# A change to a kernel

A Trainium2 kernel in raw Bass. Each change is traced through the code before it is run; then its result is given, and at the end why.

## The inputs

From the reference program:

~~~python
D_MODEL = 2048
BATCH = 1
SEQ = 256
DEPTH = 2
CHUNK = 64
N_MIXERS = 2
POOL_WINDOWS = (2, 4, 8, 16)
N_POOL_GROUPS = len(POOL_WINDOWS)
POOL_GROUP_DIM = D_MODEL // N_POOL_GROUPS
HGRN_EXPAND = 128
HGRN_HEADS = D_MODEL // HGRN_EXPAND
HGRN_DK = HGRN_EXPAND
HGRN_DV = D_MODEL // HGRN_HEADS
D_FF = -(-8 * D_MODEL // (3 * 256)) * 256
N_MOD = 6
EPS = 1e-6
kernel_name = 'hybrid_pool_hgrn2_adaln_trunk'
_drawn_inputs = setup_inputs
def setup_inputs(seed: int = 0) -> dict:
    key = jax.random.key(seed)
    ks = jax.random.split(key, 16)
    n_pool = (DEPTH + 1) // 2
    n_hgrn = DEPTH // 2
    D, G = D_MODEL, POOL_GROUP_DIM
    nrm = jax.random.normal
    f32 = jnp.float32
    return {
        'x': nrm(ks[0], (BATCH, SEQ, D), f32),
        'c': nrm(ks[1], (BATCH, D), f32),
        'norm_mix_gain': 1.0 + 0.02 * nrm(ks[2], (DEPTH, D), f32),
        'norm_ffn_gain': 1.0 + 0.02 * nrm(ks[3], (DEPTH, D), f32),
        'w_ada': 0.5 * D ** -0.5 * nrm(ks[4], (DEPTH, D, N_MOD * D), f32),
        'b_ada': 0.02 * nrm(ks[5], (DEPTH, N_MOD * D), f32),
        'pool_w': G ** -0.5 * nrm(ks[6], (n_pool, N_POOL_GROUPS, G, G), f32),
        'pool_scale': 1.0 + 0.02 * nrm(ks[7], (n_pool, D), f32),
        'hgrn_w_in': D ** -0.5 * nrm(ks[8], (n_hgrn, D, 4 * D), f32),
        'hgrn_w_out': D ** -0.5 * nrm(ks[9], (n_hgrn, D, D), f32),
        'hgrn_norm_gain': 1.0 + 0.02 * nrm(ks[10], (n_hgrn, D), f32),
        'hgrn_lb': 1.0 + 0.1 * nrm(ks[11], (DEPTH, D), f32),
        'w_ffn_in': D ** -0.5 * nrm(ks[12], (DEPTH, D, 2 * D_FF), f32),
        'w_ffn_out': D_FF ** -0.5 * nrm(ks[13], (DEPTH, D_FF, D), f32),
        'final_gain': 1.0 + 0.02 * nrm(ks[14], (D,), f32),
    }
def setup_inputs(seed=0):
    import zlib
    import numpy as np
    out = dict(_drawn_inputs(seed))
    spreads = {}
    factors = {'norm_mix_gain': 5.737,
     'norm_ffn_gain': 6.68,
     'pool_scale': 8.0,
     'hgrn_norm_gain': 8.0,
     'hgrn_lb': 3.54,
     'final_gain': 2.781}
    for name, (base, spread) in spreads.items():
        noise = np.random.default_rng([zlib.crc32(name.encode()), seed]).standard_normal(out[name].shape)
        drawn = base * np.exp(spread * noise) if base else spread * noise
        out[name] = __import__('jax').numpy.asarray(drawn.astype(out[name].dtype))
    for name, factor in factors.items():
        out[name] = (out[name] * factor).astype(out[name].dtype)
    return out
~~~

## The kernel

This version passes the check below. Parts that the changes do not touch are left out, as marked.

~~~python
from contextlib import ExitStack
import numpy as np
import concourse.bass as bass
from concourse import mybir
F32 = mybir.dt.float32
F32R = mybir.dt.float32r
BF16 = mybir.dt.bfloat16
ALU = mybir.AluOpType
ACT = mybir.ActivationFunctionType
AXX = mybir.AxisListType.X
P = 128
CH = 512
EPS = 1e-6
WINDOWS = (2, 4, 8, 16)
# ... lines 15 to 24 left out
def due(step, n, first, last):
    return [k for k in range(n) if first + k * (last - first + 1) // n == step]
def build(nc, x, c, norm_mix_gain, norm_ffn_gain, w_ada, b_ada, pool_w, pool_scale, hgrn_w_in,
          hgrn_w_out, hgrn_norm_gain, hgrn_lb, w_ffn_in, w_ffn_out, final_gain, out):
    D = x.shape[2]
    TB = x.shape[1] // P
    S = TB * P
    KD = D // P
    NCH = D // CH
# ... lines 34 to 36 left out
    HG = CH // P
    HALF = KD // 2
    NL = 3 + len(LEVELS)
    UW = 2 * CH
    UB = UW // P
# ... lines 42 to 48 stand in the diff
    TURN = 5
    HID = TURN + 8
    UPD = 16
    SUM = 3
    LA, LD = 7, 5
# ... lines 54 to 69 left out
    FFN_IN = [HALF] * (4 * NA) + [KD] * (2 * (NF - NA))
    STEPS = [HG] * NCH + FFN_IN + [KF] * NCH + [KD] * (5 * NCH) + FFN_IN + [KF] * NCH
    START = [sum(STEPS[:n]) for n in range(len(STEPS) + 1)]
    def pairs_through(chunk):
        return (START[chunk + 1] + (WFIRST if chunk == C_WOUT else 0)) // 2
    A0, H0, W0, A1, OUT1 = (START[n] for n in (C_A0, C_H, C_WOUT, C_A1, C_OUT1))
# ... lines 76 to 82 stand in the diff
              ((1, SC_M, 1), OUT0 + 14, OUT0 + 68, None), ((0, G_F, 1), OUT0 + 76, OUT0 + 132, OUT0 + 144),
              ((1, SH_F, 0), H0 + 24, H0 + 72, None), ((1, SC_F, 0), H0 + 82, H0 + 130, None),
              ((1, G_M, 0), H0 + 140, H0 + 188, None), ((1, G_M, 1), H0 + 200, H0 + 248, W0 + 47),
              ((1, SH_F, 1), A1 + 2, A1 + 50, None), ((1, SC_F, 1), A1 + 56, A1 + 106, A1 + 116),
              ((1, G_F, 0), OUT1 - 116, OUT1 - 60, None), ((1, G_F, 1), OUT1 + 46, OUT1 + 84, OUT1 + 110)]
    UNITS = HEAD + [b[0] for b in BEHIND]
    SPAN = {len(HEAD) + n: b[1:3] for n, b in enumerate(BEHIND)}
    TAKE = {len(HEAD) + n: b[3] or b[2] + SUM + 8 for n, b in enumerate(BEHIND)}
    UNIT = {u: n for n, u in enumerate(UNITS)}
# ... lines 92 to 98 stand in the diff
    def is_gate(u):
        return UNITS[u][1] in (G_M, G_F)
    ctx = ExitStack()
    with ctx:
        def sb(name, shape, dt=F32, where=ctx):
            return where.enter_context(nc.sbuf_tensor(name, shape, dt))
        def sem(name):
            return ctx.enter_context(nc.semaphore(name))
        ones = sb("ones", [P, P])
        cols = sb("cols", [P, P])
        cond = sb("cond", [P, KD])
        mod = sb("mod", [P, 2, 2 * KD])
        gain = sb("gain", [P, KD])
        zero = sb("zero", [P, KD])
# ... lines 113 to 118 left out
        bias = sb("bias", [97, CH])
        FILL = 192
        sb("fill", [P, FILL], mybir.dt.uint8)
        xs = sb("xs", [P, TB, D])
# ... lines 123 to 127 left out
        ada = sb("ada", [P, ADA, UW])
        acc = sb("acc", [P, UW])
        feat = sb("feat", [P, 2, 2, S])
        gate = sb("gate", [P, 2, CH])
# ... lines 132 to 138 stand in the diff
            edge = sb("edge", [P, HG, PAD], where=pooling)
            inv = sb("inv", [P, PAD], where=pooling)
            lbt = sb("lbt", [P, 4, KD], where=pooling)
            rows = sb("rows", [P, P], where=pooling)
            ada_head = sb("ada_head", [P, ADA_HEAD - ADA, UW], where=pooling)
        with ExitStack() as partial:
            part_gate = sb("part_gate", [P, NF, TB, CH], where=partial)
            part_value = sb("part_value", [P, NA, TB, CH], where=partial)
        with ExitStack() as hgrn:
            fT = sb("fT", [P, HG, S], where=hgrn)
            kT = sb("kT", [P, HG, S], where=hgrn)
            bT = sb("bT", [P, HG, S], where=hgrn)
            qT = sb("qT", [P, HG, S], where=hgrn)
            dec = sb("dec", [P, 2, HG, S], where=hgrn)
            kdec = sb("kdec", [P, 2, HG, S], where=hgrn)
            qdec = sb("qdec", [P, 2, HG, P], where=hgrn)
            sdiag = sb("sdiag", [P, HG, TB, P], where=hgrn)
            scross = sb("scross", [P, HG, P], where=hgrn)
            smask = sb("smask", [P, HG * TB, P // 2], where=hgrn)
            vt = sb("vt", [P, TB, CH], where=hgrn)
            sg = sb("sg", [P, TB, CH], where=hgrn)
            og = sb("og", [P, TB, D], where=hgrn)
            keep = sb("keep", [P, HG * S], BF16, where=hgrn)
            masks = sb("masks", [P, len(LEVELS), P // 2], where=hgrn)
        g_hi = sb("g_hi", [P, KF, S], F32R)
        g_lo = sb("g_lo", [P, KF, S], F32R)
        ident = sb("ident", [P, P])
        junk = sb("junk", [P, CH], BF16)
        def bank_use(half, i, what, j=0):
            order = ["f", "q", "s"] + [("l", k) for k in range(NL - 2) if k % 2 == half]
            if i == NCH - 1:
                order = ["f", "q", "s"]
                steps = [(at, ("l", k)) for k, at in enumerate(LEVEL[i]) if k % 2 == half]
                steps += [(at, ("t", k)) for k, at in enumerate(TURN_OUT)]
                order += [x for _, x in sorted(steps)]
            order += ["o", ("t", NCH - 1)]
            return USES_BEFORE[half] + i * (4 + (NL - 2) // 2) + order.index((what, j) if what in "lt" else what) + 1
# ... lines 176 to 180 left out
        small = [ctx.enter_context(nc.psum_tensor(f"small{i}", [P, CH], F32)) for i in range(2)]
        modp = ctx.enter_context(nc.psum_tensor("modp", [P, 2, CH], F32))
        C_GMIX, C_GFFN, C_HGAIN, C_LB = KD, 3 * KD, 5 * KD, 6 * KD
        raw_loaded = [sem(f"raw_loaded{i}") for i in range(RAW)]
        ada_loaded = [sem(f"ada_loaded{i}") for i in range(ADA_HEAD)]
        ada_free = [sem(f"ada_free{i}") for i in range(ADA_HEAD)]
        params_loaded = sem("params_loaded")
        x_loaded = sem("x_loaded")
# ... lines 189 to 194 stand in the diff
        hgrn_consts = sem("hgrn_consts")
        w_used = sem("w_used")
        unit_reduced = sem("unit_reduced")
        small_full = [sem(f"small_full{i}") for i in range(2)]
        hi_ready = sem("hi_ready")
        unit_taken = sem("unit_taken")
# ... lines 201 to 212 left out
        unit_summed = sem("unit_summed")
# ... lines 214 to 243 left out
        def ada_buffer(slot):
            return ada[:, slot] if slot < ADA else ada_head[:, slot - ADA]
        def ada_arrived(eng, n):
            slot, before = ada_slot(n)
            eng.wait_ge(ada_loaded[slot], 16 * (before + 1))
        def ada_used(eng, n):
            slot, before = ada_slot(n)
            eng.wait_ge(ada_free[slot], before + 1)
        def unit_buffer(u):
            return feat_acc if u < len(HEAD) and u % 2 else acc[:, :]
        def buffer_uses(u):
            return u - 1 if u < len(HEAD) else max(u, len(HEAD) - 1) if u > len(HEAD) else len(HEAD) - 1
        block = ctx.enter_context(nc.Block())
        @block.sync
        def _(sp):
            t = Tally()
            def load_w(src):
                n = t.get("raw")
                slot = n % RAW
                if n >= RAW:
                    sp.wait_ge(lo_ready, n - RAW + 1)
                sp.dma_start(raw[:, slot], src.rearrange("(a p) n -> p a n", p=P)).then_inc(raw_loaded[slot], 16)
                t.tick("raw")
            def load_ada():
# ... lines 268 to 280 stand in the diff
                sp.dma_start(ada_buffer(slot), w_ada[layer, k * P:(k + 1) * P, at:at + UW]).then_inc(ada_loaded[slot], 16)
                t.tick("ada")
            def load_unit(first=0, last=KD):
                for _ in range(first, last):
                    load_ada()
            def load_chunk(src, at, first, n, loaded=0):
                for s in range(n):
                    if s % 2 == 0 and s >= loaded:
                        k = first + s
                        load_w(src[k * P:(k + 2) * P, at:at + CH])
                    for span in SPAN.values():
                        for _ in due(t.get("step"), KD, *span):
                            load_ada()
                    t.tick("step")
            at = 0
            for src in (c, norm_mix_gain, norm_ffn_gain, hgrn_norm_gain, hgrn_lb):
# ... lines 297 to 310 stand in the diff
            sp.dma_start(pscale[:, :, :].rearrange("p a n -> p (a n)"),
                         pool_scale[0:1, :].to_broadcast([P, D])).then_inc(pscale_loaded, 16)
            load_unit()
            load_unit()
            load_unit(0, 10)
            for s in range(0, AHEAD, 2):
                load_w(w_ffn_in[0, s * P:(s + 2) * P, 0:CH])
            load_unit(10, KD)
            def load_ffn_in(layer):
                for part in range(2):
                    for j in range(NA):
                        for o in range(2):
                            load_chunk(w_ffn_in[layer], o * F + j * CH, part * HALF, HALF, 0 if layer or part or j or o else AHEAD)
                for j in range(NA, NF):
                    for o in range(2):
                        load_chunk(w_ffn_in[layer], o * F + j * CH, 0, KD)
# ... lines 327 to 329 left out
            load_chunk(hgrn_w_in[0], D, 0, KD)
            load_chunk(hgrn_w_in[0], 0, 0, KD)
            for i in range(NCH):
                load_chunk(hgrn_w_in[0], i * CH + 2 * D, 0, KD)
                load_chunk(hgrn_w_in[0], i * CH + 3 * D, 0, KD)
                if i + 1 < NCH:
                    load_chunk(hgrn_w_in[0], i * CH + (D + CH), 0, KD)
                    load_chunk(hgrn_w_in[0], i * CH + CH, 0, KD)
            for first, n in ((0, WFIRST), (WFIRST, HG)):
                for half in range(2):
                    load_chunk(hgrn_w_out[0], half * CH, first, n)
# ... lines 341 to 345 left out
            assert t.get("ada") == KD * len(UNITS)
            for slot in range(2):
                ada_used(sp, t.get("ada") - ADA + slot)
            sp.dma_start(fgain, final_gain.rearrange("(a n) -> a n", a=1).to_broadcast([P, D])).then_inc(fgain_loaded, 16)
            for tb in range(TB):
                sp.wait_ge(y_ready, tb + 1)
                sp.dma_start(out[0, tb * P:(tb + 1) * P, :], xs[:, tb]).then_inc(stored, 16)
            sp.wait_ge(stored, 16 * TB)
# ... lines 354 to 356 left out
        def _(pool):
            pool.memset(ident[:, :], 0.0).then_inc(consts, 1)
            pool.memset(ones[:, :], 1.0).then_inc(consts, 1)
            pool.memset(zero[:, :], 0.0).then_inc(consts, 1)
# ... lines 361 to 364 left out
            pool.affine_select(out=ident[:, :], in_=ident[:, :], compare_op=ALU.not_equal, fill=1.0,
# ... lines 366 to 372 left out
            for j, h in enumerate(LEVELS):
# ... lines 374 to 377 left out
            for j, h in enumerate(LEVELS):
# ... lines 379 to 382 left out
        def _(pe):
# ... lines 384 to 390 left out
            def segment(chunk, hi, lo, first, n, after=None, before=None, begin=True, end=True):
# ... lines 392 to 394 left out
                for s in range(n):
                    if before is not None:
                        before(s)
                    g, k = t.get("step"), first + s
                    slot = g // 2 % SPL
                    wh, wl = w_hi[:, slot, g % 2], w_lo[:, slot, g % 2]
                    if g % 2 == 0:
                        pe.wait_ge(lo_ready, g // 2 + 1)
                    for tb in range(TB):
                        ts = slice(tb * P, (tb + 1) * P)
                        o = prod[par][:, tb]
                        pe.matmul(o, hi[:, k, ts], wh, start=(begin and s == 0), stop=False)
                        pe.matmul(o, hi[:, k, ts], wl, start=False, stop=False)
                        mm = pe.matmul(o, lo[:, k, ts], wh, start=False, stop=(end and s == n - 1))
                    if g % 2:
                        mm.then_inc(w_used, 1)
# ... lines 411 to 413 left out
                    for u, (_, last) in SPAN.items():
                        if g == last + SUM:
                            reduce_unit(u)
            def product(hi, lo, first=0, after=None, before=None):
                chunk = t.get("chunk")
                segment(chunk, hi, lo, first, STEPS[chunk], after, before)
                t.tick("chunk")
            def h_product(after=None, before=None, first=0):
# ... lines 422 to 462 stand in the diff
                    mm = pe.matmul(modp[:, o], ones[:, :], a[:, o * CH:(o + 1) * CH], start=not begun, stop=True)
                mm.then_inc(unit_reduced, 1)
            def turn(block_of):
                for half in range(2):
                    bank(half)
                    for j in range(2):
                        for tb in range(TB):
                            o = (j * TB + tb) * P
                            mm = pe.transpose(small[half][:, o:o + P], block_of(tb, 2 * half + j), ident[:, :])
                    filled(mm, half)
            def turn_tok():
                turn(lambda tb, b: tok[:, tb, b * P:(b + 1) * P])
            def turn_normalised():
                t.tick("tok")
                pe.wait_ge(tok_ready, t.get("tok"))
                turn_tok()
# ... lines 479 to 481 left out
            def features(k):
                if k == 0:
                    turn_normalised()
                if k % HG == 0 and k // HG + 1 < NCH:
                    turn_normalised()
                if k % 2 == 0:
                    t.tick("h")
                    pe.wait_ge(h_ready, t.get("h"))
            pe.wait_ge(consts, N_CONSTS)
# ... lines 491 to 520 stand in the diff
                        turn_normalised()
                        if layer:
                            turn_normalised()
                    if s % 2 == 0:
                        t.tick("h")
                        pe.wait_ge(h_ready, t.get("h"))
                def second_features(_):
                    if t.get("step") - 1 in (FEATURES_B[layer] + 2, FEATURES_B[layer] + 10):
                        turn_normalised()
# ... lines 530 to 535 left out
                for j in range(NF):
                    def turn_before(s):
                        if s == TURN:
                            if j <= NA:
                                pe.wait_ge(hidden_ready, layer * NA + j)
                                turn_tok()
                            else:
                                turn_hidden(C_B[layer] + 2 * j - 1)
                    h_product(turn_before if j else None, None if j else second_half, HALF if j < NA else 0)
                    h_product(None, None, HALF if j < NA else 0)
# ... lines 546 to 559 left out
            def turn_heads(i, what, block_of, j=0):
                for half in range(2):
                    use = bank_use(half, i, what, j)
                    bank_of(half, use)
                    for b in range(2):
                        for tb in range(TB):
                            o = (b * TB + tb) * P
                            mm = pe.transpose(small[half][:, o:o + P], block_of(tb, 2 * half + b), ident[:, :])
                    mm.then_inc(small_full[half], 1)
            def self_scores(i, k):
# ... lines 570 to 573 left out
                for hd in (2 * k, 2 * k + 1):
                    for blk in range(TB):
                        o = ((hd % 2) * TB + blk) * P
                        ts = slice(blk * P, (blk + 1) * P)
                        mm = pe.matmul(small[k][:, o:o + P], kT[:, hd, ts], qT[:, hd, ts], start=True, stop=True)
                mm.then_inc(small_full[k], 1)
            def level_scores(i, j):
# ... lines 581 to 583 left out
                for hd in range(HG):
                    if j == 0:
                        mm = pe.matmul(small[b][:, hd * P:(hd + 1) * P], kdec[:, b, hd, 0:P], qdec[:, b, hd, :],
                                       start=True, stop=True)
                        continue
                    for blk in range(TB):
                        o = (hd * TB + blk) * H
                        mm = pe.matmul(small[b][:, o:o + H], kdec[:, b, hd, blk * P:(blk + 1) * P],
                                       qdec[:, b, hd, blk * H:(blk + 1) * H], start=True, stop=True)
                mm.then_inc(small_full[b], 1)
            def output(i):
                pe.wait_ge(s_ready, i + 1)
                evacuated(pe, C_H + 4 * i + 2)
                for tb in range(TB):
                    bank_of(tb, bank_use(tb, i, "o"))
                    for hd in range(HG):
# ... lines 600 to 602 left out
                        mm = pe.matmul(small[tb][:, hs], sdiag[:, hd, tb], vt[:, tb, hs], start=(tb == 0), stop=True)
                    mm.then_inc(small_full[tb], 1)
# ... lines 605 to 646 left out
        def _(act):
            t = Tally()
            def hi():
                n = t.get("pair")
                r, slot = n % RAW, n % SPL
                act.wait_ge(raw_loaded[r], 16 * (n // RAW + 1))
                if n >= SPL:
                    act.wait_ge(w_used, n - SPL + 1)
                act.activation(w_hi[:, slot], raw[:, r], ACT.Copy).then_inc(hi_ready, 1)
                t.tick("pair")
# ... lines 657 to 659 left out
            def chunk(before=None, done=0):
                for k in range(STEPS[t.get("chunk")]):
                    for u, at in TAKE.items():
                        if t.get("step") == at:
                            take_unit(u)
                    if before is not None:
                        before(k)
                    if k >= done and k % 2 == 0:
                        hi()
                    t.tick("step")
                t.tick("chunk")
            def take_unit(u):
                layer, section, half = UNITS[u]
                act.wait_ge(unit_reduced, u + 1)
                if is_gate(u):
                    earlier = sum(is_gate(v) for v in range(u))
                    if earlier:
                        act.wait_ge(x_updated, 2 * earlier)
                    act.activation(gate[:, :, :], modp[:, :, :], ACT.Copy).then_inc(unit_taken, 1)
                    return
                at = (KD if section in (SC_M, SC_F) else 0) + half * UB
                act.activation(mod[:, 0 if section < SH_F else 1, at:at + UB], modp[:, 0, 0:UB], ACT.Copy).then_inc(unit_taken, 1)
# ... lines 682 to 692 left out
            def sqrt_table():
                if t.get("table"):
                    act.wait_ge(table_ready, t.get("table"))
                act.activation(spare[:, :], zero[:, 0:1], ACT.Sqrt).then_inc(table_ready, 1)
# ... lines 697 to 704 left out
            def modulate(gains, shifts, n, into=None):
                for half in range(2):
# ... lines 707 to 709 left out
                    for j in range(2):
                        k = n * HG + 2 * half + j
                        dst = feat[:, half, j] if into is None else into[:, 2 * half + j, PAD:]
                        ins = act.activation(dst, small[half][:, j * S:(j + 1) * S], ACT.Identity,
                                             bias=shifts[:, k:k + 1], scale=gains[:, k:k + 1])
# ... lines 715 to 725 left out
                act.activation(dst, prod[chunk_at % 2][:, :, :], func).then_inc(prod_free[chunk_at % 2], 1)
            act.wait_ge(cols_ready, 1)
            act.activation(cond[:, :], cols[:, 0:KD], ACT.Silu).then_inc(cond_ready, 1)
            act.wait_ge(lb_max, 3)
# ... lines 730 to 736 stand in the diff
            take_unit(0)
            act.wait_ge(x_loaded, 16 * TB)
            for n in range(NCH):
                square(n)
            root()
# ... lines 742 to 756 stand in the diff
            for _ in range(HG):
                hi()
            square_updated(0)
            square_updated(1)
            take_unit(5)
# ... lines 762 to 765 left out
            take_unit(6)
# ... lines 767 to 769 left out
            take_unit(7)
# ... lines 771 to 774 left out
            def ffn_in(layer):
                base_a, base_b, second = C_A[layer], C_B[layer], FEATURES_B[layer]
                shifts = mod[:, 1, 0:KD]
                def part_of(chunk_at):
                    j, o = (chunk_at - base_a) // 2, chunk_at % 2
                    return (part_value if o else part_gate)[:, j]
                for c2 in range(2 * NA):
                    def in_a(k):
                        if c2 == 0 and k == 0:
                            act.wait_ge(gain_ready, 6 if layer else 3)
                            modulate(gain, shifts, 0)
                            modulate(gain, shifts, 1)
                        if t.get("step") == second + 8:
                            act.wait_ge(gain_ready, 7 if layer else 4)
                            modulate(gain, shifts, 2)
                        if t.get("step") == second + 16:
                            modulate(gain, shifts, 3)
# ... lines 792 to 794 left out
                for j in range(NF):
# ... lines 796 to 798 left out
                    def in_value(k):
                        if j and k in (HID - HALF, HID - HALF + 1):
                            take_hidden(j - 1, k - HID + HALF)
# ... lines 802 to 809 left out
            def ffn_out(layer):
# ... lines 811 to 817 left out
                if layer == 0:
# ... lines 819 to 835 left out
            def modulate_output(n):
                for half in range(2):
                    act.wait_ge(small_full[half], bank_use(half, NCH - 1, "t", n))
                    act.wait_ge(h_ready, t.get("h") - 1)
                    for j in range(2):
                        k = n * HG + 2 * half + j
                        ins = act.activation(feat[:, half, j], small[half][:, j * S:(j + 1) * S], ACT.Identity,
                                             bias=zero[:, k:k + 1], scale=cols[:, C_HGAIN + k:C_HGAIN + k + 1])
                    ins.then_inc(small_free[half], 1)
                    t.tick("h")
            def recurrence(_):
                for i in range(NCH):
# ... lines 848 to 864 left out
                    if i == NCH - 1 and at - 1 - LA in TURN_OUT:
                        modulate_output(TURN_OUT.index(at - 1 - LA))
# ... lines 867 to 879 left out
            for _ in range(4 * NCH - 1):
                chunk(recurrence)
            def in_wout(k):
                recurrence(k)
                for n, at in enumerate(WUPDATE):
# ... lines 885 to 897 left out
        def _(dve):
            t = Tally()
            def lo():
                n = t.get("pair")
                r, slot = n % RAW, n % SPL
                dve.wait_ge(hi_ready, n + 1)
                dve.tensor_tensor(w_lo[:, slot], raw[:, r], w_hi[:, slot], ALU.subtract).then_inc(lo_ready, 1)
                t.tick("pair")
            def ahead():
                for _ in range(AHEAD // 2):
                    lo()
            def chunk(after=None, done=0, before=None):
                for k in range(STEPS[t.get("chunk")]):
                    if before is not None:
                        before(k)
                    if k >= done and k % 2 == 0:
                        lo()
                    if after is not None:
                        after(k)
                    for span in SPAN.values():
                        for _ in due(t.get("step"), KD, *span):
                            fold()
                    t.tick("step")
                t.tick("chunk")
            def fold():
                u = t.get("unit")
                first, last = folded(u)
                k = first + t.get("folds")
                n = u * KD + k
                slot, _ = ada_slot(n)
                a = unit_buffer(u)
# ... lines 929 to 934 stand in the diff
                    ada_used(dve, n - 1)
                    ins = dve.scalar_tensor_tensor(a, ada_buffer(slot), cond[:, k:k + 1], a, ALU.mult, ALU.add)
# ... lines 937 to 948 stand in the diff
                for _ in range(n):
                    fold()
            def norm_root():
                dve.wait_ge(squared, t.get("sq"))
                dve.tensor_reduce(rstd[:, :], ssq[:, :, :], AXX, ALU.add).then_inc(var_step, 1)
                t.tick("var")
                dve.wait_ge(var_step, t.get("var"))
                dve.tensor_scalar(rstd[:, :], rstd[:, :], 1.0 / D, EPS, ALU.mult, ALU.add).then_inc(var_step, 1)
# ... lines 957 to 960 left out
            def gains_of(gains, branch, first, n, unit):
                dve.wait_ge(unit_taken, unit + 1)
                dve.scalar_tensor_tensor(gain[:, first:first + n], mod[:, branch, KD + first:KD + first + n], 1.0,
                                         cols[:, gains + first:gains + first + n], ALU.add, ALU.mult).then_inc(gain_ready, 1)
            def norm_prepare(gains, branch, unit):
                gains_of(gains, branch, 0, KD, unit)
                norm_root()
            def normalise(n, turned=0):
                if n == 0:
                    dve.wait_ge(rstd_ready, t.get("norm"))
                if t.get("small1") + turned:
                    dve.wait_ge(small_full[1], t.get("small1") + turned)
                if t.get("upd"):
                    dve.wait_ge(x_updated, t.get("upd"))
                for tb in range(TB):
                    ins = dve.tensor_scalar(tok[:, tb], xs[:, tb, n * CH:(n + 1) * CH], rstd[:, tb:tb + 1], None, ALU.mult)
                ins.then_inc(tok_ready, 1)
# ... lines 978 to 987 left out
            def features(k):
                if k == 0:
                    normalise(0)
                    for n in range(2):
                        normalise(n + 1, 1)
                        split_feat(n)
                if k % HG == 0 and k // HG >= 2:
                    if k // HG + 1 < NCH:
                        normalise(k // HG + 1, 1)
                    split_feat(k // HG)
            def update(chunk_at, at, gates, unit):
                par = chunk_at % 2
                multiplied(dve, chunk_at)
                dve.wait_ge(unit_taken, unit + 1)
# ... lines 1002 to 1008 left out
                dve.tensor_tensor(xc, xc, tok[:, :, :], ALU.add).then_inc(x_updated, 1)
# ... lines 1010 to 1022 left out
            dve.tensor_tensor(lbt[:, 0], lbt[:, 2], lbt[:, 3], ALU.add).then_inc(lb_ready, 1)
# ... lines 1024 to 1029 left out
            dve.tensor_tensor(lbt[:, 0], lbt[:, 2], lbt[:, 3], ALU.add).then_inc(lb_ready, 1)
# ... lines 1031 to 1033 left out
            dve.tensor_scalar(upper[:, :], lower[:, :], -1.0, 1.0, ALU.mult, ALU.add).then_inc(lb_ready, 1)
            dve.wait_ge(cond_ready, 1)
            t.tick("sq", NCH * TB)
            def pool_group(n, w, between):
                src, span, lo_end = padded, 1, 1
                def done(ins):
                    ins.then_inc(pool_step, 1)
                    t.tick("pool")
                    between()
                    dve.wait_ge(pool_step, t.get("pool"))
                t.tick("small0")
                t.tick("small1")
                dve.wait_ge(small_free[0], t.get("small0"))
                dve.wait_ge(small_free[1], t.get("small1"))
                while span < w:
                    dst = win[0] if src is not win[0] else win[1]
                    done(dve.tensor_tensor(dst[:, :, lo_end:], src[:, :, lo_end:],
                                           src[:, :, lo_end - span:PAD + S - span], ALU.add))
                    src, span = dst, 2 * span
                    lo_end += span
                h = padded[:, :, PAD:]
                done(dve.scalar_tensor_tensor(diff[:, :, :], src[:, :, PAD:], 1.0 / w, h, ALU.mult, ALU.subtract))
                done(dve.tensor_tensor(edge[:, :, 0:w], src[:, :, PAD:PAD + w],
                                       inv[:, 0:w].unsqueeze(1).to_broadcast([P, HG, w]), ALU.mult))
                done(dve.tensor_tensor(diff[:, :, 0:w], edge[:, :, 0:w], h[:, :, 0:w], ALU.subtract))
                split_h(diff[:, :, :], n * HG, HG).then_inc(h_ready, 2)
            def pool_update(n):
                dve.wait_ge(pscale_loaded, 16)
                dve.wait_ge(unit_taken, 5 + n // 2)
                dve.tensor_tensor(pscale[:, n], pscale[:, n], gate[:, n % 2], ALU.mult).then_inc(pscale_ready, 1)
                dve.wait_ge(pscale_ready, n + 1)
# ... lines 1065 to 1115 stand in the diff
                dve.tensor_tensor(tok[:, :, :], tok[:, :, :], prod[1][:, :, :], ALU.mult).then_inc(prod_free[1], 1)
            def low_hidden(j, half):
                t.tick(f"small{half}")
                t.tick("hid")
# ... lines 1120 to 1123 left out
            def ffn_in(layer):
                base_b, second = C_B[layer], FEATURES_B[layer]
                def in_a(_):
                    g = t.get("step")
                    if g == second:
                        gains_of(C_GFFN + layer * KD, 1, HALF, HALF, UNIT[(layer, SC_F, 1)])
                        normalise(2)
                    if g == second + 8:
                        normalise(3, 1)
# ... lines 1133 to 1135 left out
                def first_half(k):
                    if k == 0:
                        if layer:
                            normalise(0)
                        normalise(1, 1)
# ... lines 1141 to 1144 left out
                def add_gate(j):
# ... lines 1146 to 1148 left out
                    dve.tensor_tensor(tok[:, :, :], prod[0][:, :, :], part_gate[:, j], ALU.add).then_inc(prod_free[0], 1)
                def add_value(j):
                    multiplied(dve, base_b + 2 * j + 1)
                    pv = part_value[:, j]
                    dve.tensor_tensor(pv, prod[1][:, :, :], pv, ALU.add).then_inc(prod_free[1], 1)
                    dve.wait_ge(silu_ready, layer * NA + j + 1)
                    evacuated(dve, base_b + 2 * j + 1)
                    dve.tensor_tensor(tok[:, :, :], tok[:, :, :], pv, ALU.mult).then_inc(hidden_ready, 1)
                for j in range(NF):
# ... lines 1158 to 1163 left out
                    def in_value(k):
                        if j < NA and k == LD - 1:
                            add_gate(j)
                        if j and k in (HID - HALF, HID - HALF + 1):
                            low_hidden(j - 1, k - HID + HALF)
# ... lines 1169 to 1171 left out
            def ffn_out(layer):
                base = C_OUT1 if layer else C_OUT0
                for n in range(NCH):
                    def in_out(k):
                        if n == 0 and k == LD - 1:
                            take_value(C_B[layer], NF - 1)
                        if n == 0 and k in (HID, HID + 1):
                            low_hidden(NF - 1, k - HID)
                        if n and k == UPD:
                            update(base + n - 1, n - 1, gate[:, (n - 1) % 2], UNIT[(layer, G_F, (n - 1) // 2)])
                    chunk(in_out)
                if layer == 0:
                    ahead()
                update(base + NCH - 1, NCH - 1, gate[:, 1], UNIT[(layer, G_F, 1)])
# ... lines 1186 to 1198 left out
            def cumulate(i):
                dve.wait_ge(log_ready, i + 1)
                dve.tensor_tensor_scan(bT[:, :, :].rearrange("p a s -> p (a s)"), keep[:, :],
                                       dec[:, 1].rearrange("p a s -> p (a s)"), 0.0, ALU.mult, ALU.add).then_inc(b_ready, 1)
# ... lines 1203 to 1229 left out
            def self_scores(i, k):
                dve.wait_ge(small_full[k], bank_use(k, i, "s"))
                dve.tensor_tensor(sdiag[:, 2 * k:2 * k + 2].rearrange("p a b s -> p (a b) s"),
                                  small[k][:, :].rearrange("p (n s) -> p n s", s=P),
                                  ident[:, :].unsqueeze(1).to_broadcast([P, 2 * TB, P]), ALU.mult).then_inc(small_free[k], 1)
            def level_scores(i, j):
# ... lines 1236 to 1252 left out
                dve.tensor_tensor(target, target, smask[:, :, :].rearrange("p n s -> p (n s)").rearrange("p (n h) -> p n h", h=h),
                                  ALU.add).then_inc(s_ready if j == NL - 3 else s_masked, 1)
            def output_norm(i):
                dve.wait_ge(osq_ready, TB * (i + 1))
                dve.tensor_reduce(hn[:, :, :].rearrange("p a b -> p (a b)"),
                                  sq.rearrange("p a (b s) -> p (a b) s", s=P), AXX, ALU.add).then_inc(ovar_step, 1)
                dve.wait_ge(ovar_step, 2 * i + 1)
                dve.tensor_scalar(hn[:, :, :], hn[:, :, :], 1.0 / P, EPS, ALU.mult, ALU.add).then_inc(ovar_step, 1)
# ... lines 1261 to 1344 left out
~~~

## The check

Each version is built for the chip and then run in the instruction-level simulator with its race detector on. The run must end, and the outputs must be finite and agree with the reference within bounds. A version can fail by a data race, a semaphore race, a deadlock, NaN or inf, wrong values, a read of memory that it has not written, or a refusal by the build. The simulator fills memory that was never written with NaN and refuses most reads of bytes that still belong to an earlier tile.

## Change 1, to the kernel above

~~~diff
--- before.py
+++ after.py
@@ -42,7 +42,7 @@
     RAW = 4
     SPL = 4
     ADA, ADA_HEAD = 4, 16
-    PE_FOLDS, PE_COLUMNS = 8, 4
+    PE_GATE, PE_ROWS = 10, 7
     AHEAD = 4
     NA = 9
     EVAC = 7
@@ -76,7 +76,7 @@
     OUT0 = START[C_OUT0]
     FEATURES_B = (A0 + 118, A1 + 118)
     SH_M, SC_M, G_M, SH_F, SC_F, G_F = range(6)
-    HEAD = [(0, SH_M, 0), (0, SC_M, 0), (0, SH_M, 1), (0, SC_M, 1), (0, G_M, 0), (0, G_M, 1), (0, SH_F, 0), (0, SC_F, 0)]
+    HEAD = [(0, SC_M, 0), (0, SH_M, 0), (0, SC_M, 1), (0, SH_M, 1), (0, G_M, 0), (0, G_M, 1), (0, SC_F, 0), (0, SH_F, 0)]
     BEHIND = [((0, SH_F, 1), A0 + 2, A0 + 50, None), ((0, SC_F, 1), A0 + 56, A0 + 106, A0 + 116),
               ((0, G_F, 0), A0 + 118, A0 + 172, None), ((1, SH_M, 0), A0 + 180, A0 + 234, None),
               ((1, SH_M, 1), A0 + 242, A0 + 296, None), ((1, SC_M, 0), A0 + 304, OUT0 + 6, None),
@@ -92,7 +92,16 @@
     def folded(u):
         if u >= len(HEAD):
             return 0, KD
-        return (PE_FOLDS, KD) if is_gate(u) else (0, KD - PE_COLUMNS)
+        return PE_GATE if is_gate(u) else PE_ROWS, KD
+    def in_columns(u):
+        return u < len(HEAD) and not is_gate(u)
+    def columns_before(u):
+        return sum(in_columns(v) for v in range(u))
+    def rows_before(u):
+        return u - columns_before(u)
+    def bias_column(u):
+        _, section, half = UNITS[u]
+        return (SH_M, SC_M, SH_F, SC_F).index(section) * KD + half * UB
     def ada_slot(n):
         head = len(HEAD) * KD
         return (n % ADA_HEAD, n // ADA_HEAD) if n < head else (n % ADA, head // ADA_HEAD + (n - head) // ADA)
@@ -132,7 +141,8 @@
         tok = sb("tok", [P, TB, CH])
         with ExitStack() as pooling:
             pscale = sb("pscale", [P, NCH, CH], where=pooling)
-            cond_rows = sb("cond_rows", [P, PE_FOLDS, P], where=pooling)
+            cond_rows = sb("cond_rows", [P, PE_GATE, P], where=pooling)
+            brows = sb("brows", [4 * KD, P], where=pooling)
             padded = sb("padded", [P, HG, PAD + S], where=pooling)
             win = [sb(f"win{i}", [P, HG, PAD + S], where=pooling) for i in range(2)]
             diff = sb("diff", [P, HG, S], where=pooling)
@@ -189,6 +199,8 @@
         bias_loaded = [sem(f"bias_loaded{i}") for i in range(2)]
         pscale_loaded = sem("pscale_loaded")
         rows_ready = sem("rows_ready")
+        brows_loaded = sem("brows_loaded")
+        row_added = sem("row_added")
         fgain_loaded = sem("fgain_loaded")
         stored = sem("stored")
         consts = sem("consts")
@@ -268,13 +280,14 @@
                 u, k = t.get("ada") // KD, t.get("ada") % KD
                 layer, section, half = UNITS[u]
                 at = section * D + half * UW
-                if k == ADA:
-                    if u > 1:
-                        sp.wait_ge(unit_summed, 2 * (u - 1))
+                if k == ADA and not in_columns(u):
+                    n = rows_before(u)
+                    if n > 1:
+                        sp.wait_ge(unit_summed, 2 * (n - 1))
                     for r in range(2):
-                        row = 64 * (u % 2) + 32 * r
+                        row = 64 * (n % 2) + 32 * r
                         sp.dma_start(bias[row:row + 1, :],
-                                     b_ada[layer:layer + 1, at + r * CH:at + (r + 1) * CH]).then_inc(bias_loaded[u % 2], 16)
+                                     b_ada[layer:layer + 1, at + r * CH:at + (r + 1) * CH]).then_inc(bias_loaded[n % 2], 16)
                 slot, before = ada_slot(t.get("ada"))
                 if before:
                     sp.wait_ge(ada_free[slot], before)
@@ -297,14 +310,18 @@
                 n = src.shape[0] * KD
                 sp.dma_start(rows[at:at + n, :], src.rearrange("l (k p) -> (l k) p", p=P)).then_inc(params_loaded, 16)
                 at += n
-            load_unit()
+            load_unit(0, ADA)
+            for n, section in enumerate((SH_M, SH_F)):
+                sp.dma_start(brows[2 * n * KD:2 * (n + 1) * KD, :],
+                             b_ada[0, section * D:(section + 2) * D].rearrange("(k p) -> k p", p=P)).then_inc(brows_loaded, 16)
+            load_unit(ADA, KD)
             for tb in range(TB):
                 sp.dma_start(xs[:, tb], x[0, tb * P:(tb + 1) * P, :]).then_inc(x_loaded, 16)
             load_unit()
             load_unit()
             load_chunk(pool_w[0, 0], 0, 0, HG)
+            load_unit()
             load_chunk(pool_w[0, 1], 0, 0, HG)
-            load_unit()
             load_unit()
             load_chunk(pool_w[0, 2], 0, 0, HG)
             load_chunk(pool_w[0, 3], 0, 0, HG)
@@ -422,41 +439,33 @@
                 product(h_hi, h_lo, first, after, before)
             def multiply_loads(u):
                 pe.wait_ge(unit_taken, u)
-                for k in range(PE_FOLDS):
+                n_rows, _ = folded(u)
+                for k in range(n_rows):
                     n = u * KD + k
                     slot, _ = ada_slot(n)
                     ada_arrived(pe, n)
                     for o in range(2):
-                        mm = pe.matmul(modp[:, o], cond_rows[:, k], ada_buffer(slot)[:, o * CH:(o + 1) * CH], start=(k == 0), stop=False)
-                    mm.then_inc(ada_free[slot], 1)
-            def multiply_columns(u, last):
-                for k in range(KD - PE_COLUMNS, KD):
-                    n = u * KD + k
-                    slot, _ = ada_slot(n)
-                    ada_arrived(pe, n)
-                    for j in range(UB):
-                        mm = pe.matmul(modp[:, 0, j:j + 1], ada_buffer(slot)[:, j * P:(j + 1) * P], cond[:, k:k + 1], start=False,
-                                       stop=(last and k == KD - 1 and j == UB - 1))
+                        mm = pe.matmul(modp[:, o], cond_rows[:, k], ada_buffer(slot)[:, o * CH:(o + 1) * CH], start=(k == 0),
+                                       stop=(in_columns(u) and k == n_rows - 1))
                     mm.then_inc(ada_free[slot], 1)
             def sum_columns(u, first, last):
-                pe.wait_ge(unit_summed, 2 * (u + 1))
                 a = unit_buffer(u)
                 for j in range(UB):
                     mm = pe.matmul(modp[:, 0, j:j + 1], a[:, j * P:(j + 1) * P], ones[:, 0:1], start=first, stop=(first or (last and j == UB - 1)))
                 mm.then_inc(unit_reduced, 1)
-            def head_unit(u):
-                if u:
-                    pe.wait_ge(unit_taken, u)
-                pe.matmul(modp[:, 0, 0:UB], ones[:, :], zero[:, 0:UB], start=True, stop=False)
-                multiply_columns(u, False)
+            def head_columns(u):
+                pe.wait_ge(row_added, columns_before(u) + 1)
+                b = bias_column(u)
+                pe.matmul(modp[:, 0, 0:UB], brows[:, :], ident[0:4 * KD, b:b + UB], start=True, stop=False)
+                ada_used(pe, u * KD + KD - 1)
                 sum_columns(u, False, True)
             def reduce_unit(u):
+                pe.wait_ge(unit_summed, 2 * (rows_before(u) + 1))
                 if not is_gate(u):
                     pe.wait_ge(unit_taken, u)
                     sum_columns(u, True, True)
                     return
                 a, begun = unit_buffer(u), u < len(HEAD)
-                pe.wait_ge(unit_summed, 2 * (u + 1))
                 if not begun:
                     pe.wait_ge(unit_taken, u)
                 for o in range(2):
@@ -491,30 +500,37 @@
             pe.wait_ge(params_loaded, 16 * 5)
             filled(pe.transpose(small[0][:, 0:P], rows[:, :], ident[:, :]), 0)
             pe.wait_ge(cond_ready, 1)
-            head_unit(0)
-            turn_normalised()
-            head_unit(1)
-            turn_normalised()
-            head_unit(2)
-            turn_normalised()
-            head_unit(3)
-            turn_normalised()
             pe.wait_ge(rows_ready, 1)
+            pe.wait_ge(brows_loaded, 16 * 2)
             def pool_product(n):
                 t.tick("h", 2)
                 pe.wait_ge(h_ready, t.get("h"))
                 h_product(first=n * HG)
+            multiply_loads(0)
+            head_columns(0)
+            multiply_loads(1)
+            turn_normalised()
+            head_columns(1)
+            multiply_loads(2)
+            turn_normalised()
+            head_columns(2)
+            multiply_loads(3)
+            turn_normalised()
+            pool_product(0)
+            head_columns(3)
             multiply_loads(4)
-            pool_product(0)
+            turn_normalised()
             pool_product(1)
             reduce_unit(4)
             multiply_loads(5)
             pool_product(2)
             pool_product(3)
             reduce_unit(5)
+            multiply_loads(6)
             turn_normalised()
-            head_unit(6)
-            head_unit(7)
+            head_columns(6)
+            multiply_loads(7)
+            head_columns(7)
             def ffn_in(layer):
                 def first_half(s):
                     if s == 0:
@@ -730,7 +746,7 @@
             act.activation(lbt[:, 2:4], lbt[:, 2:4], ACT.Exp).then_inc(lb_exp, 1)
             act.wait_ge(consts, N_CONSTS)
             act.wait_ge(cond_ready, 1)
-            for k in range(PE_FOLDS):
+            for k in range(PE_GATE):
                 rows_k = act.activation(cond_rows[:, k], ones[:, :], ACT.Identity, bias=zero[:, 0:1], scale=cond[:, k:k + 1])
             rows_k.then_inc(rows_ready, 1)
             t.tick("small0")
@@ -742,15 +758,17 @@
             take_unit(1)
             act.wait_ge(gain_ready, 1)
             modulate(gain, mod[:, 0, 0:KD], 0, padded)
-            take_unit(2)
             act.wait_ge(h_ready, 2)
             modulate(gain, mod[:, 0, 0:KD], 1, padded)
-            for _ in range(HG):
-                hi()
+            take_unit(2)
+            hi()
+            hi()
             take_unit(3)
             act.wait_ge(gain_ready, 2)
             act.wait_ge(h_ready, 4)
             modulate(gain, mod[:, 0, 0:KD], 2, padded)
+            hi()
+            hi()
             act.wait_ge(h_ready, 6)
             modulate(gain, mod[:, 0, 0:KD], 3, padded)
             take_unit(4)
@@ -929,6 +947,12 @@
                 if k == first and buffer_uses(u) > 0:
                     dve.wait_ge(unit_reduced, buffer_uses(u))
                 ada_arrived(dve, n)
+                if in_columns(u) and k == last - 1:
+                    ada_used(dve, n - 1)
+                    ada_used(dve, u * KD + first - 1)
+                    row = a[0:1, :].rearrange("p (a n) -> p a n", a=2)
+                    dve.tensor_tensor(row, row, modp[0:1, :, :], ALU.add).then_inc(row_added, 1)
+                    dve.wait_ge(row_added, columns_before(u) + 1)
                 if k == first:
                     ins = dve.tensor_scalar(a, ada_buffer(slot), cond[:, k:k + 1], None, ALU.mult)
                 else:
@@ -937,12 +961,14 @@
                 ins.then_inc(ada_free[slot], 1)
                 t.tick("folds")
                 if k == last - 1:
-                    ada_used(dve, n)
-                    dve.wait_ge(bias_loaded[u % 2], 32 * (u // 2 + 1))
-                    for r in range(2):
-                        row = 64 * (u % 2) + 32 * r
-                        b = a[row:row + 1, r * CH:(r + 1) * CH]
-                        dve.tensor_tensor(b, b, bias[row:row + 1, :], ALU.add).then_inc(unit_summed, 1)
+                    if not in_columns(u):
+                        ada_used(dve, n)
+                        at = rows_before(u)
+                        dve.wait_ge(bias_loaded[at % 2], 32 * (at // 2 + 1))
+                        for r in range(2):
+                            row = 64 * (at % 2) + 32 * r
+                            b = a[row:row + 1, r * CH:(r + 1) * CH]
+                            dve.tensor_tensor(b, b, bias[row:row + 1, :], ALU.add).then_inc(unit_summed, 1)
                     t.tick("unit")
                     t.n["folds"] = 0
             def folds(n):
@@ -1065,51 +1091,51 @@
                 update(n, n, pscale[:, n], 4 + n // 2)
             def nothing():
                 pass
-            folds(KD - PE_COLUMNS)
-            folds(6)
+            folds(KD - PE_ROWS)
+            folds(1)
             norm_root()
-            folds(3)
+            gains_of(C_GMIX, 0, 0, HALF, 0)
+            folds(2)
             normalise(0)
-            folds(3)
+            folds(4)
+            normalise(1, 1)
+            folds(2)
             dve.wait_ge(consts, N_CONSTS)
-            folds(3)
-            gains_of(C_GMIX, 0, 0, HALF, 1)
-            normalise(1, 1)
-            folds(1)
             pool_group(0, WINDOWS[0], fold)
+            normalise(2, 1)
+            folds(5)
+            gains_of(C_GMIX, 0, HALF, HALF, 2)
+            pool_group(1, WINDOWS[1], nothing)
+            lo()
+            lo()
+            folds(5)
+            normalise(3, 1)
             folds(4)
-            folds(2)
-            normalise(2, 1)
-            folds(1)
-            pool_group(1, WINDOWS[1], fold)
-            folds(4)
-            gains_of(C_GMIX, 0, HALF, HALF, 3)
-            normalise(3, 1)
-            for _ in range(HG):
-                lo()
             pool_group(2, WINDOWS[2], nothing)
-            pool_group(3, WINDOWS[3], fold)
-            folds(KD - PE_FOLDS - 7)
+            lo()
+            lo()
+            folds(KD - PE_GATE)
+            pool_group(3, WINDOWS[3], nothing)
             pool_update(0)
             pool_update(1)
             for _ in range(HG):
                 lo()
-            folds(KD - PE_FOLDS)
-            folds(3)
+            folds(KD - PE_GATE)
+            folds(2)
             pool_update(2)
             folds(2)
             pool_update(3)
             folds(2)
             norm_root()
+            folds(1)
+            normalise(0)
             folds(2)
-            normalise(0)
-            folds(3)
-            folds(9)
+            gains_of(C_GFFN, 1, 0, HALF, 6)
             t.tick("step", HG * NCH)
             t.tick("chunk", NCH)
+            folds(5)
             ahead()
-            folds(3)
-            gains_of(C_GFFN, 1, 0, HALF, 7)
+            folds(4)
             def take_value(base, j):
                 multiplied(dve, base + 2 * j + 1)
                 evacuated(dve, base + 2 * j)
~~~

### Trace

1. The hunks in order.
- Constants: `PE_GATE` = 10 and `PE_ROWS` = 7 replace 8 and 4.
- `HEAD`: SC now precedes SH in each pair. Units are 0 SC_M0, 1 SH_M0, 2 SC_M1, 3 SH_M1, 4 and 5 gates, 6 SC_F0, 7 SH_F0.
- `folded` and the helpers: row/column counts and the bias column index.
- SBUF: `cond_rows` grows, `brows` [64, 128] is new. Semaphores `brows_loaded` and `row_added` are new.
- SP: bias rows are loaded only for row units, `brows` is loaded, and a `load_unit` moves.
- PE: `multiply_loads` serves all head units, `head_columns` is new, the order changes.
- ACT: ten `cond_rows` writes, `take_unit(2)` and the `hi()` calls move.
- DVE: a row add from `modp` before the last fold, and a new fold schedule.

2. Space and aliasing. Could `ident`, placed after `g_lo`, now lie under the pooling tensors? `g_hi` + `g_lo` take 2 × 44 × 256 × 4 = 90112 bytes. Pooling grows by 1024 + 512 bytes. With a PAD near 16 it sums to about 81216 bytes, so `ident` stays clear and the peak does not rise. `part_gate` is first written after FFN products that PE issues behind `head_columns(7)`, so the later reads of `cond_rows` and `brows` are over.

3. Bias columns. `brows` rows 0–31 hold SH_M, SC_M and rows 32–63 hold SH_F, SC_F. `bias_column` gives 16 for unit 0, 0 for unit 1, 24 for unit 2, 48 for unit 6, 32 for unit 7. The matmul with K = 64 and `ident[0:64, b:b+8]` yields `brows[b+j, m]`, the wanted layout. PE waits `brows_loaded` 32, the full count of both DMAs. Values are right.

4. PSUM flags. `multiply_loads(0)` starts both banks at k = 0 and stops at k = 6. The bias matmul in `head_columns` uses `start=True` on bank 0, clearing the old bits; `sum_columns` then adds to columns 0–7, whose bits were just set. For gates, k = 0..9 are left open and `reduce_unit` adds with `start=False`. Does DVE read `modp` while PE writes? At k = 15 it waits for slot 6, the last row matmul; PE waits `row_added` before writing again. Closed.

5. The row add. `ada_used(dve, n - 1)` covers fold 14. The add reads SBUF and one PSUM operand, both shaped [1, 2, 512]. The wait on `row_added` (1, 2, 3, 4, then 5, 6) precedes the last fold, which PE awaits through slot 15. Each contribution is counted once: seven on PE, nine on DVE.

6. Fold counts. Unit 0: 9. Unit 1: 1+2+4+2 = 9. Unit 2: 4 from `pool_group(0)` + 5 = 9. Unit 3: 5+4. Units 4 and 5: 6 each. Unit 6: 2+2+2+1+2 = 9. Unit 7: 5+4. All match `folded`.

7. Bias ring. Unit 4 has n = 0 (row 0), unit 5 n = 1 (row 64), unit 8 n = 2 waiting `unit_summed` 2. Reductions wait 2, 4, 6. The DVE waits are 32, 32, 64. Consistent.

8. Deadlock. Turn 3 needs `normalise(2, 1)`, which needs turn 2. `pool_product(0)` needs lo pairs 1–2, which follow `pool_group(1)` and the `hi()` pair after `take_unit(2)`. `head_columns(3)` needs the last fold of unit 3, after `normalise(3, 1)` has waited for turn 3, already issued. ACT reaches `modulate(..., 2)` after unit 3 and frees the bank for turn 4. SP's third pool chunk waits for lo pair 1, the fourth for pairs 3 and 4, made before the gate folds. No cycle appears.

9. The reordered HEAD and ACT's own reads. `take_unit(1)` writes `mod[:, 0, 0:8]` (section SH_M), then `act.wait_ge(gain_ready, 1)`, then `modulate(gain, mod[:, 0, 0:KD], 0, padded)` reads it as `bias=shifts[:, k:k + 1]`. What orders the write before the read? Formerly unit 0 was SH and unit 1 SC, and `gains_of(..., 1)` waited `unit_taken` 2, so `gain_ready` 1 proved both writes finished. Now `gains_of(C_GMIX, 0, 0, HALF, 0)` waits only `unit_taken` 1. The shift write increments `unit_taken` to 2, which ACT is not shown awaiting.

10. Could another wait carry it? The bank signal for turn 1 comes from PE before `head_columns(1)`, so before `take_unit(1)` could even begin. PE does wait `unit_taken` 2 in `multiply_loads(2)`, but only afterwards, ahead of turn 2. The first lines in `modulate`'s half loop are left out; nothing printed there names `unit_taken`, and its arguments carry no unit.

11. The same for the second half: `take_unit(3)` writes `mod[:, 0, 8:16]`. Then `gain_ready` 2 rests on `unit_taken` 3, `h_ready` 4 on `pool_group(1)`, and turn 3 precedes `head_columns(3)`. None follows the write. Unit 7 (SH_F0) has a similar shape, with lines left out nearby.

12. Is ACT's program order enough? The Trainium skill's VectorE page reports a ScalarE accumulator output used as the next op's `scale` being read stale without a semaphore, and says AWS's compiler treats a same-engine read-after-write as needing one. This kernel follows that discipline: ACT waits `cond_ready` before reading its own `cond`, and DVE waits `var_step` and `row_added`.

13. Weighing. Space, arithmetic, counts and slot order close. The shift columns are written and read on ACT with no printed wait after the write, on every schedule, first at unit 1. The likely report is a data race on `mod`; the remaining doubt is the omitted waits in `modulate`.

Verdict before the run: it fails with a data race (chance of passing: 14 in 100).

### Result

The version failed with a data race.

~~~text
RaceCondition: Single-core race (core 0)
READ(mod) without proper synchronization with prior op WRITE(mod) which is Activation instruction #23, but this READ is only synchronized with Activation instructions through #22.
Prior Instruction I-12913 : ACT Activation wait:S[unit_reduced]>=2 out=[dt.float32@mod_set:[[64, 128], [1, 8]]] in=[dt.float32@modp_set:[[1024, 128], [1, 8]], 0, 1, 0] func=ActivationFunctionType.Copy  update:S[unit_taken]++1
Current Instruction I-12916 : ACT Activation wait:S[small_full0]>=2 out=[dt.float32@padded_set+16:[[1088, 128], [1, 256]]] in=[dt.float32@small0_set:[[512, 128], [1, 256]], dt.float32@mod_set:[[64, 128], [1, 1]], dt.float32@gain_set:[[16, 128], [1, 1]], 0] func=ActivationFunctionType.Identity 
~~~

## Trying a fix

Step 9 found it: I-12913, raising `unit_taken` to 2, is `take_unit(1)`'s shift write, #23. I-12916 reads `mod`, ordered only through #22. Waits on `unit_taken` 2 and 4 must precede the reads. Step 11's sibling units need this; unit 7 likely does too, so it waits for 8.

~~~diff
--- before.py
+++ after.py
@@ -757,4 +757,5 @@
             root()
             take_unit(1)
+            act.wait_ge(unit_taken, 2)
             act.wait_ge(gain_ready, 1)
             modulate(gain, mod[:, 0, 0:KD], 0, padded)
@@ -765,4 +766,5 @@
             hi()
             take_unit(3)
+            act.wait_ge(unit_taken, 4)
             act.wait_ge(gain_ready, 2)
             act.wait_ge(h_ready, 4)
@@ -787,4 +789,5 @@
             ahead()
             take_unit(7)
+            act.wait_ge(unit_taken, 8)
             def take_hidden(j, half):
                 filled(half)
~~~

Each `take_unit` raises `unit_taken` by one, so counts 2, 4 and 8 prove that the shift writes of units 1, 3 and 7 have finished. ACT has already issued the awaited increments and issues the next one only after the wait, so neither deadlock nor a semaphore race follows. No memory or arithmetic changes. The remaining risk is a second fault in the new schedule that the first report hid, especially near left-out lines. Chance of passing: 86 in 100.

The patched version passed the check.

The pass confirms that the added order closes the reported race and that no further fault stops the check; the patched version was not run on a chip. The patch cures the fault and keeps the change. No run tested the unit 3 or unit 7 wait alone. What ACT runs between the unit 7 wait and the first read of that shift is partly left out.

## Why change 1 failed

The rule, from the message and the skill's VectorE page, is that program order on one engine does not make a read-after-write safe. Before the change SC followed SH, so `gains_of(C_GMIX, 0, 0, HALF, 1)` waited for both writes and `gain_ready` carried them to ACT. The stale reads measured there are of a `[P,1]` statistic, of an accumulator output and of the tail of a tile just written; for this plain output used as a bias, harm on a chip is likely, not run.

The trace in hindsight. The forecast was right, and by the real cause. Steps 9 and 10 decided it. One detail in step 8 is short: SP's third pool chunk loads the fifth and sixth pairs, so with `RAW` = 4 it waits for lo pairs 1 and 2, not pair 1 alone; both `lo()` calls follow `pool_group(1)`, so the conclusion stands. Recounts agree: 90112 and 81216 bytes, nine folds per column unit, six per gate, bias columns 16, 0, 24, 48, 32.

Step 2 assumed a PAD near 16; the message's `padded` row of 1088 = 4 × 272 confirms 16. Step 10 left open the omitted lines of `modulate`; the message shows that no wait there covers the write. Step 11's second site was real by the printed code. So was unit 7, which that step left vague: `gain_ready` 3 proves only `unit_taken` 7, while the shift write brings it to 8. Both are closed in the patched version. Its pass supports the closures in steps 2 to 8 in the simulator.

To carry over. When units that share a completion counter are reordered, recheck each reader that relied on a later unit's count to cover an earlier write, including reads by the engine that made the write.
